# A change to a kernel

A Trainium2 kernel in raw Bass. Each change is traced through the code before it is run; then its result is given, and at the end why.

## The inputs

From the reference program:

~~~python
D_MODEL = 1024
BATCH = 1
SEQ = 512
DEPTH = 1
GRID_W = 64
CTX_LEN = 256
HEAD_DIM = 64
N_Q_HEADS = 8
N_KV_HEADS = 2
Q_PER_KV = N_Q_HEADS // N_KV_HEADS
ATTN_WIDTH = N_Q_HEADS * HEAD_DIM
KV_WIDTH = N_KV_HEADS * HEAD_DIM
WINDOW = 128
BLOCK = 128
ROPE_BASE = 10000.0
ROPE_PAIRS = HEAD_DIM // 4
CONV_WIDTH = D_MODEL // 2
CONV_K = 3
PEER_HEADS = 8
PEER_KEY_DIM = 256
PEER_N_KEYS = 128
PEER_N_EXPERTS = PEER_N_KEYS * PEER_N_KEYS
PEER_TOPK = 16
PEER_CHUNK = 128
N_MOD = 6
EPS = 1e-6
NEG_INF = -1e30
PROJ_SIZES = (ATTN_WIDTH, KV_WIDTH, KV_WIDTH, CONV_WIDTH, CONV_WIDTH, CONV_WIDTH, D_MODEL, D_MODEL)
PROJ_WIDTH = sum(PROJ_SIZES)
PROJ_SPLITS = tuple(int(s) for s in np.cumsum(PROJ_SIZES)[:-1])
KV_START = ATTN_WIDTH
KV_END = ATTN_WIDTH + 2 * KV_WIDTH
DEPTH_2 = 2
CHUNK = 64
N_MIXERS = 2
MLSTM_HEADS = 4
MLSTM_DK = 128
MLSTM_DV = 256
CONV_W = 4
POOL_WINDOWS = (2, 4, 8, 16)
POOL_GROUPS = 4
POOL_GW = D_MODEL // POOL_GROUPS
MEM_LEN = 256
XATTN_HEADS = 4
def setup_inputs(seed=0):
    out = dict(first_inputs(seed))
    for name, value in second_inputs(seed + 1).items():
        if name != "x":
            out[name + "_2"] = value
    return out
def setup_inputs(seed=0):
    import zlib
    import numpy as np
    out = dict(_drawn_inputs(seed))
    spreads = {}
    factors = {'attn_sink': 8.0,
     'final_g': 2.722,
     'mlstm_norm_g_2': 137.648,
     'pool_scale_2': 62.54,
     'mlp_b1_2': 8.0,
     'mlp_b2_2': 6.344}
    for name, (base, spread) in spreads.items():
        noise = np.random.default_rng([zlib.crc32(name.encode()), seed]).standard_normal(out[name].shape)
        drawn = base * np.exp(spread * noise) if base else spread * noise
        out[name] = jnp.asarray(drawn.astype(out[name].dtype))
    for name, factor in factors.items():
        out[name] = (out[name] * factor).astype(out[name].dtype)
    return out
~~~

## The kernel

This version passes the check below. Parts that the changes do not touch are left out, as marked.

~~~python
from contextlib import ExitStack
import concourse.bass as bass
from concourse import mybir
import numpy as np
ALU = mybir.AluOpType
ACT = mybir.ActivationFunctionType
AX = mybir.AxisListType
F32 = mybir.dt.float32
F32R = mybir.dt.float32r
U32 = mybir.dt.uint32
P = 128
D = 1024
KB = D // P
T = 512
TT = T // P
# ... lines 16 to 26 left out
PICKS = 128
UNIT = 32
NPICKS = T // P * PICKS
UNITS = NPICKS // UNIT
EARLY = NPICKS // 2
QUERY_AT, QUERY_EVERY = 4, 7
MEM_AT, MEM_EVERY = 120, 8
H = T // 2
# ... lines 35 to 69 left out
def plan():
# ... lines 71 to 103 left out
    for half in range(2):
        section(f"lstm{half}", [1] * 17)
# ... lines 106 to 116 left out
SECTIONS, DONE, NTILES = plan()
DIRECT = range(SECTIONS["pq2"][0], SECTIONS["lstm1"][0])
# ... lines 119 to 124 left out
def out_banks():
    first, last = SECTIONS["lstm0"][1], SECTIONS["lstm1"][1]
    banks = [o % (2 if first <= o < last else RING) for o in range(len(DONE))]
    return banks, [banks[:o].count(b) for o, b in enumerate(banks)]
OUT_BANK, OUT_TURN = out_banks()
# ... lines 130 to 136 left out
BACK_OF = {kind: j for j, kind in enumerate(BACK_KIND)}
def back_reads():
    pairs = [BACK_KIND[j][0] for j in range(0, BACK_TILES, 2)]
    return [sum(1 if kind else 2 for kind in pairs[p % 2:p + 1:2]) for p in range(len(pairs))]
BACK_READS = back_reads()
# ... lines 142 to 148 stand in the diff
    counts.update({xq + 1: 1, xq + 2: 1, xq + 3: 1, xq + 5: 1, xq + 7: 1, xo + 3: 1, xo + 7.1: 1, xo + 7.3: 1})
    counts.update({mlp + 63.1: 1, mlp + 63.3: 2, mlp + 63.4: 1})
    counts.update({pool: 1, pool + 0.1: 1, pool + 1.1: 2, pool + 1.3: 1})
    counts.update({xq3 + 1: 1, xq3 + 2: 1, xq3 + 3: 1, xq3 + 5: 1, xq3 + 7: 1, xo3 + 3: 1, xo3 + 7.1: 1, xo3 + 7.3: 1})
    left = BACK_TILES - sum(counts.values())
    counts.update({mlp + 5 * j + 8: 1 for j in range(left)})
    assert 0 <= left <= 12
    return [(at, sum(c for a, c in counts.items() if a <= at)) for at in sorted(counts)]
# ... lines 157 to 160 left out
def back_before(at):
    return max([0] + [count for place, count in BACK_PLACES if place < at - 0.01])
# ... lines 163 to 166 left out
def back_loads():
    order, j = [], BACK_RING
    for n in range(DIRECT.stop + RING, NTILES):
        at = n - RING + 0.05 if direct(n - RING) else n - 2 * RING + 2
        while j < BACK_TILES and back_tile_place(j - BACK_RING) < at:
            order.append((n, j))
# ... lines 173 to 177 left out
def last_tiles():
    at, last = -1, []
    for kind, count in DONE:
        at = count - 1 if kind == "tile" else at
# ... lines 182 to 187 stand in the diff
               "xo1": 1.2}
# ... lines 189 to 195 stand in the diff
    ends, at = {first - 1: (EARLY, head)}, 0.0
    def by(at):
        return head + round((NPICKS - head) * at / total)
    for n in range(first, last):
        begin = ends[n - 1][1]
        at += length[n]
# ... lines 202 to 208 stand in the diff
    return PICK_ENDS[n][gap] if n in PICK_ENDS else EARLY if n < SECTIONS["lstm0"][0] else NPICKS
FIRST_DOTS = 18
FIRST_PICKS, SPLIT_PICKS, BACK_PICKS = 96, 474, 490
SLOT_OPENS = {122: 3, 252: 6, 300: 9}
def slot_uses():
    free, slots = [4, 5, 7, 8, 10, 11, 0, 1, 2, 12, 13, 14, 15], []
    for p in range(NPICKS):
        if p == FIRST_PICKS:
            for slot in (10, 11):
                free.remove(slot)
        if p == EARLY:
            free.remove(7)
        if p == SPLIT_PICKS:
            for slot in (12, 13, 14, 15):
                free.remove(slot)
        if p == BACK_PICKS:
            for slot in (0, 1):
# ... lines 226 to 232 stand in the diff
        before.append(last.get(slot))
        uses.append(slots[:p + 1].count(slot))
        last[slot] = p
    return slots, before, uses
SLOT, SLOT_BEFORE, SLOT_USES = slot_uses()
ADD_LAG = 3
def on_dve(p):
    return 336 <= p < 462 and p // 2 % 2 == 1 and p % PICKS < PICKS - 4
ON_PE = [sum(not on_dve(q) for q in range(p)) for p in range(NPICKS + 1)]
ON_DVE = [p - ON_PE[p] for p in range(NPICKS + 1)]
TOP_AT = {u: 2 + 16 * (u - 1) + (6 if u >= UNITS // 2 else 0) for u in range(1, UNITS)}
TOP_UNIT = {at: u for u, at in TOP_AT.items()}
N3 = 6
SEMAPHORES = (
    "tile_done", "early_done", "bank_free0", "bank_free1", "bank_free2", "bank_free3", "w_loaded0", "w_loaded1",
    "w_loaded2", "w_loaded3", "w_split", "consts_in", "tables_in", "vecs_in", "ctx_in", "conds_in", "mod_dot", "mod_in0",
    "mod_in1", "mod_in2", "mod_in3", "x_in", "mod_used", "stored",
    "zeros_set", "w_upper", "values_turned", "values_copied", "summed", "stats_read",
# ... lines 251 to 257 stand in the diff
    "rows_ready", "decay_turned", "floor_read", "max_spread", "lstm_weighted",
    "qk_ready", "head_rms_read", "decay_copied", "decay_arg", "floor_spread",
    "head_squares", "head_rms", "lstm_split", "pool_split", "back_loaded0", "back_loaded1", "back_loaded2", "back_loaded3",
# ... lines 261 to 264 left out
    "conv_in", "best_ready", "best_exp", "mem_in", "peer_added",
# ... lines 266 to 268 left out
def build(nc, a, out):
    ctx = ExitStack()
    with ctx:
        def sb(name, shape, dt=F32):
            return ctx.enter_context(nc.sbuf_tensor(name, shape, dt))
        sems = {name: ctx.enter_context(nc.semaphore(name)) for name in SEMAPHORES}
        def sem(name):
            return sems[name]
# ... lines 277 to 299 left out
        slots_all = placed("slots", [P, 8, 2 * D], split_at)
        xhi_h, xlo_h, yhi_h, ylo_h = (placed(name, [P, KB, H], split_at + 4 * (8192 + 2048 * j), F32R)
                                      for j, name in enumerate(("xhi_h", "xlo_h", "yhi_h", "ylo_h")))
# ... lines 303 to 309 left out
        psum = ctx.enter_context(nc.psum_tensor("psum", [P, 8, 512], F32))
        def const(name, rows=P):
            at, n = _CONST[name]
            return consts[0:rows, at:at + n]
        def vec(name, j, rows=P):
# ... lines 315 to 318 left out
        ident, ones = const("ident"), const("ones")
# ... lines 320 to 357 left out
        bests = [const("perm")[:, 32 * j:32 * j + 32] for j in range(4)]
        rank = const("iota")[:, 0:TOPK]
        shifts, totals = small[:, 44:46], small[:, 46:48]
        indices = const("cos").bitcast(U32)
        gates = const("sin")
        slots = [slots_all[:, j, :] for j in range(6)] + [flat_acc[:, 2048:4096]] + [slots_all[:, j, :] for j in (6, 7)]
        slots += [ar(6144, 2 * D), ar(8320, 2 * D), ar(8320 + 2 * D, 2 * D)]
        slots += [split_slots[:, j, :] for j in range(4)]
        def peer_tokens(t, r, half):
            place = slots[SLOT[PICKS * t + PICKS - 1]][:, r * D:(r + 1) * D]
            return place[:, half * T:(half + 1) * T]
# ... lines 369 to 382 left out
        lv = tiles_of(4096, TT, D)
        row_sum = lk[:, :, H:T]
# ... lines 385 to 389 left out
        frow, mrow = const("cos", 4)[:, 0:H], const("sin", 4)[:, 0:H]
# ... lines 391 to 396 left out
        def unit(u):
            m, g, qt = u // 8, u // 4 % 2, u % 4
            return m, g, qt, max(0, qt - 1), min(TT - 1, qt + 1)
        def bank(b):
            return psum[:, b, :]
# ... lines 402 to 412 stand in the diff
            return SECTIONS[f"conv{i}"][1]
        def attn_product(u):
            if u < 10:
# ... lines 416 to 423 left out
        def wide(b, n):
            return psum[:, b:b + (n + 511) // 512, :].rearrange("p b n -> p (b n)")[:, 0:n]
# ... lines 426 to 432 left out
        def wait_back_read(eng, p):
            eng.wait_ge(back_free[p % 2], BACK_READS[p])
# ... lines 435 to 439 left out
        def first_tile(section):
            return SECTIONS[section][0]
        def wait_product(eng, o, shift=0):
            kind, count = DONE[o]
            eng.wait_ge(tile_done if kind == "tile" else early_done, count + shift)
        def wait_bank(eng, o, shift=0):
            if OUT_TURN[o]:
                eng.wait_ge(bank_free[OUT_BANK[o]], OUT_TURN[o] + shift)
        def free(ins, o):
            ins.then_inc(bank_free[OUT_BANK[o]], 1)
        def wait_read(eng, o, shift=0):
            eng.wait_ge(bank_free[OUT_BANK[o]], OUT_TURN[o] + 1 + shift)
# ... lines 452 to 488 left out
        def _(sp):
# ... lines 490 to 534 left out
            for slot in (0, 1):
                last = max(p for p in range(NPICKS) if SLOT[p] == slot)
                assert not on_dve(last) and last < NPICKS - 1
                sp.wait_ge(sem("pick_used"), ON_PE[last] + 1)
# ... lines 539 to 548 left out
            for half in range(2):
                for k in range(KB):
                    sp.wait_ge(sem("affine_done"), 8 * (3 + 2 * N3 + half) + k + 1)
# ... lines 552 to 555 left out
        def _(pool):
# ... lines 557 to 559 left out
            def gather(p):
                if p % UNIT == 0:
                    pool.wait_ge(sem("picked"), p // UNIT + 1)
                slot, q = SLOT[p], SLOT_BEFORE[p]
                if q is None and (slot < 3 or slot >= 12):
                    pool.wait_ge(tile_done, n)
                elif q is None and slot == 3:
                    pool.wait_ge(tile_done, first_tile("memk"))
                    pool.wait_ge(sem("tokens_copied"), 2 * TT)
                elif q is None and slot == 10:
                    pool.wait_ge(sem("tokens_copied"), TT)
# ... lines 571 to 579 left out
                ).then_inc(sem(f"experts_in{slot}"), 16)
            def slot_left(q):
                if q % PICKS == PICKS - 1:
                    pool.wait_ge(sem("peer_turned"), 2 * (q // PICKS) + 2)
                elif on_dve(q):
                    pool.wait_ge(sem("pick_added"), ON_DVE[q] + 1)
                else:
                    pool.wait_ge(sem("pick_used"), ON_PE[q] + 1)
# ... lines 588 to 598 left out
        def _(pe):
# ... lines 600 to 644 left out
            def norm_sums(ni, cols=T, mean=False, w=work, means=True):
                pe.wait_ge(sem("summed"), 8 * (ni + 1))
# ... lines 647 to 725 left out
            def attn_scores(u):
                m, g, qt, lo, hi = unit(u)
                rows = slice(64 * g, 64 * g + 64)
# ... lines 729 to 748 left out
            def attn_values(u):
                m, g, qt, lo, hi = unit(u)
                rows = slice(64 * g, 64 * g + 64)
# ... lines 752 to 830 left out
            def turn_later(i):
                t, half = i // 2, i % 2
                pe.wait_ge(sem("tokens_copied"), TT + i)
                for k in range(4):
                    mm = pe.transpose(bank(4)[:, k * P:(k + 1) * P], later[:, 4 * half + k, t * P:(t + 1) * P], ident)
# ... lines 836 to 846 left out
            def expert_sum(p):
# ... lines 848 to 851 left out
                t, c = p // PICKS, p % PICKS
                if c == 0:
                    pe.wait_ge(sem("peer_added"), 8 * t) if t else pe.wait_ge(sem("tokens_copied"), TT)
                if p == 0:
                    pe.wait_ge(sem("key_scores_copied"), HP)
                pe.wait_ge(sem("diagonal"), p + 1)
                v = slots[SLOT[p]][:, D:2 * D]
                for half in range(2):
                    mm = pe.matmul(bank(6 + half), diag(p), v[:, half * T:(half + 1) * T], start=(c == 0),
                                   stop=(c == PICKS - 1))
                mm.then_inc(sem("pick_used"), 1)
            def expert_pair(p):
                t, c = p // PICKS, p % PICKS
                if c == 1 and peer_bank(t - 1) == 6:
                    pe.wait_ge(sem("peer_added"), 8 * t)
                pe.wait_ge(sem("diagonal"), ON_PE[p] + 1)
                for half in range(2):
                    for q in (p - 1, p):
                        for r in range(2):
                            rows = slice(64 * r, 64 * r + 64)
                            to = 64 * (r ^ (q % 2))
                            mm = pe.matmul(psum[to:to + 64, 4 + 2 * r + half, :], diag(q)[rows, :],
                                           slots[SLOT[q]][rows, D + half * T:D + (half + 1) * T], start=(c == 1),
                                           stop=(c == PICKS - 1))
                        if half:
# ... lines 877 to 884 stand in the diff
                    for k in range(4):
                        f = slice(k * P, (k + 1) * P)
                        if t < TT // 2:
                            mm = pe.transpose(bank(peer_bank(t) + half)[:, f], peer_tokens(t, 0, half)[:, f], ident)
# ... lines 889 to 898 stand in the diff
                if m >= 2:
                    pe.wait_ge(sem("values_copied"), turned + m - 1)
                turn_values(src[:, m % 2, :], tiles, bank(at + m % 2))
            n, o = SECTIONS["memk"]
            for p in range(EARLY):
                expert_sum(p)
                if p % PICKS == PICKS - 1:
                    turn_peer(p // PICKS)
                m, at = (p - QUERY_AT) // QUERY_EVERY, (p - QUERY_AT) % QUERY_EVERY
                if 0 <= m < HP and at == 0:
                    linear(first_tile("pq2") + m, query_out(HP + m), lambda k: later[:, k, :], None, H)
# ... lines 910 to 914 left out
                if 0 <= m < 2 * KB and at == 0:
                    if m == 0:
                        pe.wait_ge(sem("mem_in"), 16)
                        pe.wait_ge(sem("key_scores_copied"), 2 * HP)
                        pe.wait_ge(sem("tokens_copied"), 2 * TT)
# ... lines 920 to 922 left out
            pe.wait_ge(sem("values_copied"), 10)
            summed = EARLY
            def sum_picks(n, more=0):
# ... lines 926 to 931 stand in the diff
                back_tiles(n)
            backed = 0
            def back_tile(j):
                kind, f = BACK_KIND[j]
# ... lines 936 to 942 stand in the diff
                if kind:
                    pe.wait_ge(sem("back_hidden"), 8 * (f // 8 + 1))
                for k in range(KB):
# ... lines 946 to 948 left out
            def back_tiles(at):
                nonlocal backed
                while backed < back_by(at):
                    back_tile(backed)
                    backed += 1
# ... lines 954 to 959 left out
            def gap_picks(section):
                last = first_tile(section) - 1
                sum_picks(last, picks_by(last, True) - picks_by(last) - 2)
            def half_linear(n, o, xs):
                linear(n, o, *xs, H)
                sum_picks(n)
            def half_linear_group(half, n, outs, ni):
                ready = (sem(f"split{ni}"), 0) if half else (sem("affine_done"), 8 * ni)
                linear_group(n, outs, ready, *x_of(half), H)
# ... lines 969 to 974 stand in the diff
                    half_linear(n + m, o + m, x_of(half))
                    if m > 9:
                        turn_copied(m - 10, o + 9, wh, HT, turned, side(half))
# ... lines 978 to 980 left out
                for t in range(HT):
                    mm = pe.transpose(bank(side(half))[:, 4 * t:4 * t + 4], arow[:, t * P:(t + 1) * P],
                                      const("ident", 4)[:, 0:4])
                mm.then_inc(sem("decay_turned"), 1)
            def half_lstm_core(half):
# ... lines 986 to 1000 left out
                for h in range(4):
                    oo = o + (firsts + 5) * h
                    pick = const("ident", 4)[:, h:h + 1].broadcast_to((4, P))
# ... lines 1004 to 1161 left out
            def half_pool(half):
                n, o = SECTIONS[f"pool{half}"]
                for m in range(KB):
                    if m in (2, 6):
                        back_tiles(n - 1 + 0.4 if m == 2 else n + 0.1)
# ... lines 1167 to 1177 left out
                    if m % 4 == 3:
                        sum_picks(n + m // 4)
            def norm(ni, n, mean=True):
                back_tiles(n + 0.1)
                norm_sums(ni, H, mean=mean, w=wh)
                back_tiles(n + 0.2)
                norm_spread(ni, H)
                back_tiles(n + 0.3)
            sum_picks(first_tile("lstm0") - 1, 6)
            for half in range(2):
                ni = 3 + N3 * half
                norm(ni, first_tile(f"lstm{half}") - 1, mean=False)
                sum_picks(first_tile(f"lstm{half}") - 1, NPICKS)
                half_lstm_in(half)
                half_lstm_core(half)
                for layer in range(2):
# ... lines 1194 to 1197 left out
                    norm(ni, first_tile(section) - 1)
# ... lines 1199 to 1201 left out
                    section = f"mlp{2 * half}" if layer == 0 else ("lstm1", "mlp3")[half]
                    if half or layer == 0:
                        norm(ni, first_tile(section) - 1)
# ... lines 1205 to 1210 stand in the diff
                        ni += 1
                        norm(ni, first_tile(f"pool{half}") - 1)
                        gap_picks(f"pool{half}")
# ... lines 1214 to 1217 left out
        def _(act):
            step = Steps(act, "act_step")
            def upper_after(n, turn=0):
# ... lines 1221 to 1224 left out
                if n == DIRECT.stop:
                    act.wait_ge(sem("pick_used"), ON_PE[SPLIT_PICKS])
                    act.wait_ge(sem("pick_added"), ON_DVE[SPLIT_PICKS])
# ... lines 1228 to 1230 left out
                act.activation(whi[:, s, :, :].rearrange("p k n -> p (k n)"), w32[:, s, :], ACT.Copy)\
                    .then_inc(sem("w_upper"), 1)
            def squares(ni, src, cols=T, ready=None, w=work, also=None):
                for k in range(KB):
                    if ready is not None:
                        ready(k)
                    if k >= 2:
                        act.wait_ge(sem("summed"), 8 * ni + k - 1)
# ... lines 1239 to 1245 left out
            def affine(ni, scale, bias, dst, cols=T, last=None, between=None, order=range(KB), w=work):
                for i, k in enumerate(order):
# ... lines 1248 to 1253 left out
                    act.activation(to, src, ACT.Identity, scale=scale(k), bias=b)\
                        .then_inc(sem("affine_done") if last is None else last, 1)
# ... lines 1256 to 1270 left out
            act.activation(cond_row, cond_rows[0], ACT.Copy).then_inc(sem("cond_ready"), 1)
# ... lines 1272 to 1300 left out
            def copy_values():
                act.wait_ge(sem("values_turned"), 1)
                act.activation(v_tok.rearrange("p t n -> p (t n)"), bank(7), ACT.Copy).then_inc(sem("values_copied"), 1)
# ... lines 1304 to 1316 left out
            def attn_copy(u):
# ... lines 1318 to 1322 left out
                act.activation(probsT[:, 0:w], wide(6, 640)[:, 0:w], ACT.Copy).then_inc(sem("turned_copied"), 1)
# ... lines 1324 to 1382 left out
            def tokens_copy(i, src):
                t, half = i // 2, i % 2
                act.wait_ge(sem("tokens_turned"), i + 1)
                act.activation(tokens[:, t, half * T:(half + 1) * T], src, ACT.Copy).then_inc(sem("tokens_copied"), 1)
# ... lines 1387 to 1404 left out
            def expert_weight(p):
                c = p % (2 * UNIT)
                act.wait_ge(sem("dotted"), p + 1)
# ... lines 1408 to 1411 left out
                act.activation(weights[:, c:c + 1], gelus[:, c:c + 1], ACT.Copy, scale=gates[:, p:p + 1])\
                    .then_inc(sem("weighed"), 1)
                if not on_dve(p):
                    act.wait_ge(sem("weighed"), p + 1)
                    if 2 <= p < EARLY:
                        act.wait_ge(sem("pick_used"), p - 1)
                    elif p >= EARLY + 4:
                        act.wait_ge(sem("pick_used"), ON_PE[p] - 3)
                    act.activation(diag(p), ident if p < EARLY else const("pair"), ACT.Copy, scale=weights[:, c:c + 1])\
                        .then_inc(sem("diagonal"), 1)
                if p - 7 in TOP_UNIT:
                    gates_exp(TOP_UNIT[p - 7])
# ... lines 1424 to 1432 stand in the diff
                               bank(at + m % 2)[:, 0:tiles * P].rearrange("p (t n) -> p t n", t=tiles), ACT.Copy)\
                    .then_inc(sem("values_copied"), 1)
            n, o = SECTIONS["memk"]
            gates_exp(0)
            for p in range(EARLY):
                expert_weight(p)
                if p % PICKS == PICKS - 1:
                    peer_copy(p // PICKS)
# ... lines 1441 to 1448 left out
                if 0 <= m < 4 and at == 6:
                    tokens_copy(TT + m, bank(4))
# ... lines 1451 to 1462 left out
            def weigh_pick(count):
                nonlocal weighted
                for _ in range(count):
                    expert_weight(weighted)
                    if weighted % PICKS == PICKS - 1:
                        peer_copy(weighted // PICKS)
                    weighted += 1
            def weigh_picks(n, gap=False):
                weigh_pick(max(0, picks_by(n, gap) - weighted))
# ... lines 1472 to 1487 left out
            def back_relus(count):
                nonlocal relued
                while 2 * relued + 2 <= count:
                    back_relu(relued)
                    relued += 1
            def half_product(o):
                weigh_picks(LAST_TILE[o])
                back_relus(back_before(LAST_TILE[o]))
                wait_product(act, o)
                return out_bank(o)
            def half_copy(dst, o, cols=H, func=ACT.Copy, **more):
                src = half_product(o)
                free(act.activation(dst, src[:, 0:cols], func, **more), o)
# ... lines 1501 to 1507 left out
            def half_post_norm(half, ni, j, ready, n, also):
                cols = slice(H * half, H * half + H)
                squares(ni, lambda k: acc_h[:, k, :], H, ready=ready, w=wh, also=also)
                first, last = picks_by(n), picks_by(n, True)
                weigh_to(min(first + 1, last))
                root(ni, H)
                if half:
                    back_relus(back_before(n + 0.2))
                def between(k):
                    weigh_to(first + (last - first) * (k + 1) // KB)
                    if half and k == 3:
                        back_relus(back_before(n + 0.4))
                affine(ni, lambda k: vec("ln_g", 8 * j + k), lambda k: vec("ln_b", 8 * j + k),
                       lambda k: xres[:, k, cols], H, w=wh,
                       between=between)
            def half_lstm_in(half):
                n, o = SECTIONS[f"lstm{half}"]
# ... lines 1525 to 1530 stand in the diff
                    act.wait_ge(sem("peer_added"), added + k + 1)
                squares(ni, lambda k: xres[:, k, cols], H, ready=ready, w=wh)
                weigh_picks(n - 1, True)
                root(ni, H)
                affine(ni, lambda k: vec("final", k), None, lambda k: xres[:, k, cols], H, w=wh)
                back_relus(back_before(n - 1 + 0.2))
# ... lines 1537 to 1556 left out
                free(act.activation(frow, out_bank(o + 8)[32:36, 0:H], ACT.Identity,
# ... lines 1558 to 1635 left out
            def back_norm(n):
                ni, at = 3 + 2 * N3, n - BACK_NORM
                if 4 <= at < 20 and at % 2 == 0:
                    k = (at - 4) // 2
                    wait_back_read(act, BACK_OF[(1, 24 + k)] // 2)
                    if k >= 2:
                        act.wait_ge(sem("summed"), 8 * ni + k - 1)
# ... lines 1643 to 1703 left out
        def _(dve):
# ... lines 1705 to 1718 left out
            def add_square(ni, k, cols=T, w=work):
                dve.wait_ge(sem("squared"), 8 * ni + k + 1)
                if k:
                    dve.wait_ge(sem("summed"), 8 * ni + k)
                    ins = dve.tensor_tensor(w[:, 5, 0:cols], w[:, 5, 0:cols], w[:, k % 2, 0:cols], ALU.add)
                else:
                    ins = dve.tensor_copy(w[:, 5, 0:cols], w[:, k % 2, 0:cols])
                ins.then_inc(sem("summed"), 1)
# ... lines 1727 to 1752 left out
            def normalise(ni, src, cols=T, mean=False, at=None, w=work):
                def centre(k):
                    step(dve.tensor_tensor(src(k), src(k), bank(norm_bank(ni))[:, 0:cols], ALU.subtract))
                if mean:
                    dve.wait_ge(sem("mean_spread"), ni - 3 if ni < 3 + N3 else ni - 4)
# ... lines 1758 to 1850 left out
            for i in range(5):
# ... lines 1852 to 1857 left out
                dve.tensor_tensor(dst, work[:, 2, :], work[:, 3, :], ALU.add).then_inc(sem("rotated"), 1)
# ... lines 1859 to 1897 left out
            def attn_split(u):
                m, g, qt, lo, hi = unit(u)
                rows = slice(64 * g, 64 * g + 64)
# ... lines 1901 to 2011 left out
            def pick_experts(u, s):
# ... lines 2013 to 2030 left out
                step(dve.tensor_reduce(top_v[:, 32 * s:32 * s + 32], look3, AX.X, ALU.add))
                step.settle()
                if s:
                    step(dve.scalar_tensor_tensor(top_v[:, 0:32], top_v[:, 0:32], float(KEYS), top_v[:, 32:64],
                                                  ALU.mult, ALU.add))
# ... lines 2036 to 2047 left out
            def expert_dot(p):
                c = p % (2 * UNIT)
                dve.wait_ge(sem(f"experts_in{SLOT[p]}"), 16 * SLOT_USES[p])
                u = slots[SLOT[p]][:, 0:D]
                if p == 0:
                    dve.wait_ge(sem("tokens_copied"), TT)
                else:
                    dve.wait_ge(sem("dotted"), p)
                if p == EARLY:
                    dve.wait_ge(sem("tokens_copied"), 2 * TT)
                if p >= 2 * UNIT:
                    dve.wait_ge(sem("gelu_ready"), p - 2 * UNIT + 1)
                dve.scalar_tensor_tensor(u, u, 1.0, tokens[:, p // PICKS, :], ALU.mult, ALU.mult,
                                         accum_out=inner[:, c:c + 1]).then_inc(sem("dotted"), 1)
                if p >= EARLY and on_dve(p - ADD_LAG):
                    add_row(p - ADD_LAG)
                for u, at in TOP_AT.items():
                    for i, work_on in enumerate((top_keys, top_pairs, pick_experts)):
# ... lines 2066 to 2070 left out
            def add_row(p):
                c = p % (2 * UNIT)
                row = slots[SLOT[p]][:, D:2 * D].rearrange("p (a n) -> p a n", n=H)
# ... lines 2074 to 2085 stand in the diff
                        dve.wait_ge(sem("peer_turned"), 2 * t + k // 4 + 1)
                    x = xres[:, k, t * P:(t + 1) * P]
                    dve.scalar_tensor_tensor(x, bank(peer_bank(t) + k // 4)[:, (k % 4) * P:(k % 4 + 1) * P],
                                             mod[:, 40 + k, 0:1], x, ALU.mult, ALU.add)\
                        .then_inc(sem("peer_added"), 1)
            dve.tensor_copy(identr, ident).then_inc(sem("ident_ready"), 1)
            n = first_tile("pq")
# ... lines 2093 to 2109 left out
            for p in range(EARLY):
                expert_dot(p)
                m, at = (p - MEM_AT) // MEM_EVERY, (p - MEM_AT) % MEM_EVERY
                if 0 <= m < 2 * KB and at == 4:
                    lower_after(first_tile("memk") + m)
                if p == PICKS + 1:
                    add_peer(0)
            dotted = EARLY
            def dot_pick(count):
# ... lines 2119 to 2124 stand in the diff
            def dot_picks(n):
                dot_pick(max(0, min(picks_by(n + 1), picks_by(n) + 2) - dotted))
            def dot_gap(n):
                dot_pick(max(0, min(NPICKS, picks_by(n, True) + 2) - dotted))
            collected = 0
            def back_collect(p):
# ... lines 2131 to 2140 left out
                dve.tensor_tensor(two, two, bank(6 + p % 2), ALU.add).then_inc(back_free[p % 2], 1)
# ... lines 2142 to 2146 left out
            def back_norm(n):
                nonlocal back_scale
                ni, at = 3 + 2 * N3, n - BACK_NORM
# ... lines 2150 to 2161 left out
            def half_product(o):
                dot_picks(LAST_TILE[o])
                back_collects(back_before(LAST_TILE[o]))
                wait_product(dve, o)
                return out_bank(o)
            def half_wait_read(o):
                dot_picks(LAST_TILE[o])
                back_collects(back_before(LAST_TILE[o]))
                wait_read(dve, o)
            def half_residual(half, ni, n, o):
                cols = slice(H * half, H * half + H)
                for k in range(KB):
                    src = half_product(o + k)
                    free(dve.scalar_tensor_tensor(acc_h[:, k, :], xres[:, k, cols], ALPHA, src[:, 0:H], ALU.mult,
                                                  ALU.add), o + k)
# ... lines 2177 to 2183 left out
            def dot_to(p):
                dot_pick(max(0, min(NPICKS, p) - dotted))
            def half_post_norm(half, ni, n):
                cols = slice(H * half, H * half + H)
                first, more = picks_by(n) + 2, picks_by(n, True) - picks_by(n)
                dot_to(first + min(1, more))
                statistics(ni, LN_EPS, H, mean=True)
                lower_after(n)
                if half:
                    back_collects(back_before(n + 0.2))
                dot_to(first + min(2, more))
                normal = normalise(ni, lambda k: acc_h[:, k, :], H, mean=True, w=wh)
                def scale(k):
                    normal(k)
                    dot_to(first + more * (k + 1) // KB)
                    if half and k == 4:
                        back_collects(back_before(n + 0.4))
                if ni == 6 + N3 * half:
                    pool_mixer(half, ni, scale)
                elif half == 0 or ni == 4 + 2 * N3:
# ... lines 2204 to 2223 left out
            def half_lstm_in(half):
                n, o = SECTIONS[f"lstm{half}"]
                ni = 3 + N3 * half
                cols = slice(H * half, H * half + H)
# ... lines 2228 to 2233 stand in the diff
                        dot_pick(1)
                    add_square(ni, k, H, wh)
                statistics(ni, EPS, H)
# ... lines 2237 to 2245 left out
                for m in range(8):
# ... lines 2247 to 2257 left out
                    for tap in (1, 2, 3):
                        ins = dve.scalar_tensor_tensor(y, lraw[:, m % 2, tap:tap + H], vec("mconv", 8 * tap + m), y,
                                                       ALU.mult, ALU.add)
                        if tap < 3:
                            step(ins)
                            step.settle()
# ... lines 2264 to 2269 stand in the diff
                step(dve.tensor_tensor(arow, arow, mrow, ALU.subtract))
                step.settle()
                step(dve.tensor_tensor_scan(frow, const("ones", 4)[:, 0:1].broadcast_to((4, H)), arow, 0.0, ALU.mult,
                                            ALU.add))
                step.settle()
                if half:
                    step(dve.tensor_scalar(frow, frow, carry[:, 0:1], None, ALU.add))
# ... lines 2277 to 2288 left out
                step(dve.tensor_tensor(frow, frow, mrow, ALU.add))
# ... lines 2290 to 2297 left out
            def half_lstm_core(half):
# ... lines 2299 to 2301 left out
                def head_stats(h):
                    st = stats[0][:, 0:HT]
                    dve.wait_ge(sem("head_rms"), 4 * half + h + 1)
                    dve.tensor_scalar(st, bank(side(half))[:, 0:HT], 1.0 / 256, LN_EPS, ALU.mult, ALU.add)\
# ... lines 2306 to 2323 left out
                for h in range(4):
# ... lines 2325 to 2327 left out
                    def decay_arg(st):
# ... lines 2329 to 2331 left out
                        dve.tensor_scalar(wh[:, 2 + i % 2, c], bank(side(half))[:, c], acol[:, 4 * st + h:4 * st + h + 1], 0.0,
                                          ALU.add, ALU.min).then_inc(sem("decay_arg"), 1)
                    decay_arg(0)
                    for st in range(sts):
# ... lines 2336 to 2345 left out
                        ins = dve.scalar_tensor_tensor(wh[:, 4 + st, c], scores[:, c], 128 ** -0.5,
# ... lines 2347 to 2353 left out
                        if st >= HT * half:
                            d = slice(s_cols(half, st), s_cols(half, st) + P)
                            ins = dve.tensor_tensor(wh[:, 4 + st, d], wh[:, 4 + st, d], const("utri"), ALU.mult)
# ... lines 2357 to 2496 left out
            def half_pool(half):
# ... lines 2498 to 2500 left out
                for k in range(KB):
# ... lines 2502 to 2504 left out
                    dve.scalar_tensor_tensor(acc_h[:, k, :], xres[:, k, cols], ALPHA, acc_h[:, k, :], ALU.mult,
                                             ALU.add).then_inc(sem("pool_added"), 1)
# ... lines 2507 to 2523 left out
def shape_constants():
    parts = {"ident": np.eye(P), "ones": np.ones((P, P)), "iota": np.tile(np.arange(P), (P, 1))}
# ... lines 2526 to 2534 left out
    before = np.where(r[None, :] >= r[:, None], 0.0, NEG)
    after = np.where(r[None, :] <= r[:, None], 0.0, NEG)
# ... lines 2537 to 2544 left out
    parts["pair"] = np.tile(np.eye(64), (2, 1))
# ... lines 2546 to 2582 left out
    for half in range(2):
# ... lines 2584 to 2629 left out
~~~

## The check

Each version is built for the chip and then run in the instruction-level simulator with its race detector on. The run must end, and the outputs must be finite and agree with the reference within bounds. A version can fail by a data race, a semaphore race, a deadlock, NaN or inf, wrong values, a read of memory that it has not written, or a refusal by the build. The simulator fills memory that was never written with NaN and refuses most reads of bytes that still belong to an earlier tile. The race detector takes semaphore waits and drains, with what follows from them, as order. Queue order serves between TensorE's matmuls and transposes, except in the row-tile case below; on another engine it does not order a compute instruction's write after an earlier compute instruction's read, whatever the distance. It also counts as data races, when nothing orders them, two engines on one PSUM bank and 32-partition quadrant, reads included; two matmuls from different row tiles of one tiling mode into one bank and quadrant; and two Pool instructions in which different Q7 cores both read or both write the same 16 partitions, the cores being counted from each operand's start partition. A wait on an engine's compute instruction covers its earlier compute instructions. Most reads of SBUF or PSUM bytes last written under another tensor's name are refused, padding included.

## Change 1, to the kernel above

~~~diff
--- before.py
+++ after.py
@@ -142,7 +142,7 @@
 def back_places():
     lstm, core, lout, xq, xo, mlp, pool, xq3, xo3, mlp3 = (
         SECTIONS[name][0] for name in ("lstm1", "core1", "lout1", "xq2", "xo2", "mlp2", "pool1", "xq3", "xo3", "mlp3"))
-    counts = {lstm - 1 + 0.1: 2, lstm - 1 + 0.3: 1}
+    counts = {lstm - 1 + 0.02: 2, lstm - 1 + 0.1: 2, lstm - 1 + 0.3: 1}
     counts.update({lstm + m: 1 for m in (1, 2, 3, 4, 5, 6, 7, 9, 11, 13, 16)})
     counts.update({core + m: 1 for m in range(8)})
     counts.update({lout + 3: 1, lout + 4: 1, lout + 6: 1, lout + 7.1: 1, lout + 7.3: 1})
@@ -182,6 +182,7 @@
         last.append(at)
     return last
 LAST_TILE = last_tiles()
+LAST_GAP = 5
 def pick_ends():
     first, last = SECTIONS["lstm0"][0], SECTIONS["lstm1"][0]
     weights = {"lstm0": 1.7, "core0": 2.4, "lout0": 1.2, "xq0": 1.6, "xo0": 1.2, "mlp0": 0.95, "pool0": 2.0, "xq1": 1.7,
@@ -189,7 +190,7 @@
     names = list(weights) + ["lstm1"]
     length = {n: weights[a] for a, b in zip(names, names[1:]) for n in range(SECTIONS[a][0], SECTIONS[b][0])}
     gaps = {SECTIONS["lout0"][0] + 7: 3.5, SECTIONS["pool0"][0] + 1: 3.5, SECTIONS["mlp0"][0] + 63: 8,
-            SECTIONS["xo0"][0] + 7: 3.5}
+            SECTIONS["xo0"][0] + 7: 3.5, last - 1: LAST_GAP}
     groups = [first, SECTIONS["xq0"][0], SECTIONS["mlp0"][0], SECTIONS["xq1"][0]]
     total = sum(length.values()) + sum(gaps.values())
     head = EARLY + 10
@@ -202,7 +203,7 @@
         end = begin if n in groups else by(at)
         at += gaps.get(n, 0)
         ends[n] = (end, by(at) if n in gaps else end)
-    assert ends[last - 1][1] == NPICKS
+    assert ends[last - 1][1] == NPICKS and ends[last - 1][0] < NPICKS
     return ends
 PICK_ENDS = pick_ends()
 def picks_by(n, gap=False):
@@ -226,7 +227,7 @@
                 free.remove(slot)
         if p in SLOT_OPENS:
             free.insert(0, SLOT_OPENS[p])
-        slots.append(free.pop(0))
+        slots.append(free.pop(next(i for i, slot in enumerate(free) if slot >= 4) if p == NPICKS - 1 else 0))
         free.append(slots[-1])
     before, uses, last = [], [], {}
     for p, slot in enumerate(slots):
@@ -251,7 +252,7 @@
     "sums_ready", "cond_ready", "split1", "split0", "rotated", "swapped", "scores_read", "scores_ready",
     "probs_ready", "turned_copied", "turned", "conv_split", "merge_split", "keys_in", "key_scores_copied",
     "key_scores", "later_tokens", "split2", "tokens_turned", "tokens_copied", "picked", "gates_ready", "dotted", "gelu_ready", "weighed",
-    "diagonal", "pick_used", "pick_added", "peer_copied", "peer_turned", "experts_in0", "experts_in1", "experts_in2",
+    "diagonal", "pick_used", "pick_added", "peer_copied", "peer_merged", "peer_turned", "experts_in0", "experts_in1", "experts_in2",
     "experts_in3", "experts_in4", "experts_in5", "experts_in6", "experts_in7", "experts_in8", "experts_in9", "experts_in10", "experts_in11",
     "experts_in12", "experts_in13", "experts_in14", "experts_in15",
     "ident_ready",
@@ -402,11 +403,11 @@
         def out_bank(o):
             return bank(OUT_BANK[o])
         def back_out(j):
-            return psum[:, 6 + j // 2 % 2, j % 2 * H:j % 2 * H + H]
+            return psum[:, (0 if j < 4 else 6) + j // 2 % 2, j % 2 * H:j % 2 * H + H]
         def side(half):
             return 2 if half == 0 else 4
         def peer_bank(t):
-            return 2 if t in (1, 2) else 6
+            return (6, 2, 2, 4)[t]
         def norm_bank(ni):
             return 2 if 3 <= ni < 3 + N3 else 4
         def conv_out(i):
@@ -877,8 +878,8 @@
                             mm.then_inc(sem("pick_used"), 1)
             def turn_peer(t):
                 if t >= TT // 2:
-                    pe.wait_ge(sem("pick_added"), ON_DVE[PICKS * t + PICKS])
                     pe.wait_ge(sem("peer_copied"), 4 * t)
+                    pe.wait_ge(sem("peer_merged"), 4 * (t - 1))
                 for half in range(2):
                     if t < TT // 2:
                         pe.wait_ge(sem("peer_copied"), 2 * t + half + 1)
@@ -889,10 +890,8 @@
                             continue
                         for r in range(2):
                             c = k * P + 64 * r
-                            pe.matmul(bank(peer_bank(t) + half)[:, c:c + 64], peer_tokens(t, r, half)[:, f], const("pair"),
-                                      start=True, stop=False)
-                            mm = pe.matmul(bank(peer_bank(t) + half)[:, c:c + 64], row_sum[:, 2 * half + k // 2, k % 2 * P:k % 2 * P + P],
-                                           ident[:, 64 * r:64 * r + 64], start=False, stop=True)
+                            mm = pe.matmul(bank(peer_bank(t) + half)[:, c:c + 64], peer_tokens(t, r, half)[:, f],
+                                           const("pair"), start=True, stop=True)
                     mm.then_inc(sem("peer_turned"), 1)
             def turn_copied(m, o, src, tiles, turned, at=4):
                 wait_read(pe, o + m)
@@ -926,6 +925,8 @@
                 nonlocal summed
                 while summed < min(picks_by(n) + more, picks_by(n, True)):
                     expert_sum(summed)
+                    if summed == NPICKS - 1:
+                        back_tiles(n + 0.02)
                     if summed % PICKS == PICKS - 1:
                         turn_peer(summed // PICKS)
                     summed += 1
@@ -936,7 +937,8 @@
                 s = j % BACK_RING
                 if j == 0:
                     pe.wait_ge(sem("affine_done"), 8 * (3 + N3))
-                    pe.wait_ge(sem("peer_added"), 8 * TT)
+                    for q in range(2):
+                        wait_bank(pe, next(o for o in range(SECTIONS["lstm1"][1], len(DONE)) if OUT_BANK[o] == q))
                 pe.wait_ge(back_loaded[s], 16 * (j // BACK_RING + 1))
                 if j >= 4 and j % 2 == 0:
                     wait_back_read(pe, j // 2 - 2)
@@ -969,6 +971,9 @@
             def half_lstm_in(half):
                 n, o = SECTIONS[f"lstm{half}"]
                 turned = 10 + 8 * half
+                if half:
+                    wait_back_read(pe, 0)
+                    wait_back_read(pe, 1)
                 half_linear_group(half, n, range(o, o + 2), 3 + N3 * half)
                 sum_picks(n + 1)
                 for m in range(2, 17):
@@ -1205,6 +1210,7 @@
                     else:
                         norm_sums(ni, H, mean=True, w=wh)
                         norm_spread(ni, H)
+                        sum_picks(first_tile("lstm1") - 1, NPICKS)
                     if layer == 0:
                         gap_picks(section)
                         half_mlp(half)
@@ -1424,9 +1430,11 @@
             def peer_copy(t):
                 act.wait_ge(sem("pick_used"), ON_PE[PICKS * (t + 1)])
                 for r in range(1 if t < TT // 2 else 2):
+                    rows = slice(0, P) if t < TT // 2 else slice(64 * (1 - r), 64 * (1 - r) + 64)
                     for half in range(2):
                         src = bank(6 + half) if t < TT // 2 else bank(4 + 2 * r + half)
-                        act.activation(peer_tokens(t, r, half), src, ACT.Copy).then_inc(sem("peer_copied"), 1)
+                        act.activation(peer_tokens(t, r, half)[rows, :], src[rows, :], ACT.Copy)\
+                            .then_inc(sem("peer_copied"), 1)
             def turn_back(m, dst, tiles, turned, at=4):
                 act.wait_ge(sem("values_turned"), turned + m + 1)
                 act.activation(dst[:, :, m * P:(m + 1) * P],
@@ -1525,6 +1533,8 @@
                 ni, turned = 3 + N3 * half, 10 + 8 * half
                 cols = slice(H * half, H * half + H)
                 added = 8 * (HT * half + HT - 1)
+                if half:
+                    back_relus(back_before(n - 1 + 0.05))
                 def ready(k):
                     if half == 0:
                         weigh_pick(2 if k == 0 else 1)
@@ -2074,12 +2084,22 @@
                 dve.wait_ge(sem("weighed"), p + 1)
                 if not any(on_dve(q) for q in range(p - p % PICKS, p)):
                     if p >= 3 * PICKS:
-                        dve.wait_ge(sem("peer_turned"), 6)
+                        dve.wait_ge(sem("peer_merged"), 4)
                     ins = dve.tensor_scalar(row_sum, row, weights[:, c:c + 1], None, ALU.mult)
                 else:
                     dve.wait_ge(sem("pick_added"), ON_DVE[p])
                     ins = dve.scalar_tensor_tensor(row_sum, row, weights[:, c:c + 1], row_sum, ALU.mult, ALU.add)
                 ins.then_inc(sem("pick_added"), 1)
+            def merge_rows(t):
+                dve.wait_ge(sem("pick_used"), ON_PE[PICKS * (t + 1)])
+                dve.wait_ge(sem("pick_added"), ON_DVE[PICKS * (t + 1)])
+                for half in range(2):
+                    for r in range(2):
+                        rows = slice(64 * r, 64 * r + 64)
+                        dve.tensor_tensor(peer_tokens(t, r, half)[rows, :].rearrange("p (a n) -> p a n", n=H),
+                                          bank(4 + 2 * r + half)[rows, :].rearrange("p (a n) -> p a n", n=H),
+                                          row_sum[rows, 2 * half:2 * half + 2, :], ALU.add)\
+                            .then_inc(sem("peer_merged"), 1)
             def add_peer(t):
                 for k in range(KB):
                     if k % 4 == 0:
@@ -2119,6 +2139,8 @@
                 nonlocal dotted
                 for _ in range(count):
                     expert_dot(dotted)
+                    if dotted == 3 * PICKS:
+                        merge_rows(2)
                     if dotted % PICKS == 3:
                         add_peer(dotted // PICKS - 1)
                     dotted += 1
@@ -2228,6 +2250,7 @@
                 if half == 0:
                     dot_pick(4)
                 else:
+                    merge_rows(TT - 1)
                     add_peer(TT - 1)
                 for k in range(KB):
                     if half == 0:
@@ -2264,6 +2287,7 @@
                         else:
                             ins.then_inc(sem("lconv_done"), 1)
                     lower_after(n + m)
+                dot_pick(max(0, picks_by(n + 8) - dotted))
                 dve.wait_ge(sem("gate_rows"), half + 1)
                 step(dve.tensor_scalar(arow, frow, 0.0, None, ALU.min))
                 step.settle()
~~~

### Trace

1. Hunks in order.
- `back_places`: two back tiles at `lstm - 1 + 0.02`, so `left` drops by 2.
- `LAST_GAP`: tile `last - 1` gets a gap, and the assert changes.
- `slot_uses`: pick 511 takes a slot >= 4.
- New semaphore `peer_merged`.
- `back_out`: j < 4 goes to banks 0 and 1. `peer_bank(3)` becomes 4.
- `turn_peer`: waits on `peer_merged`, with one matmul per (k, r).
- `sum_picks`: back tiles before the last turn.
- `back_tile(0)`: two `wait_bank` calls replace `peer_added`.
- PE `half_lstm_in(1)`: two `wait_back_read`.
- Early `sum_picks(..., NPICKS)` after the last half-0 norm.
- `peer_copy`: 64 rows only for t >= 2.
- ACT `half_lstm_in(1)`: an early relu.
- `add_row`: waits on `peer_merged` 4.
- `merge_rows` added, called after dot 384 and in `half_lstm_in(1)`. A catch-up `dot_pick` before `gate_rows`.

2. Is the assert `0 <= left <= 12` kept? The old printed counts are 3 + 11 + 8 + 5 + 8 + 4 + 5 + 8 = 52. `BACK_TILES` is in left-out lines. `(1, 24 + k)` and `8 * (f // 8 + 1)` suggest 32 + 32 = 64, so `left` goes from 12 to 10.

3. Merge arithmetic. `expert_pair` writes `psum[to:to + 64, 4 + 2 * r + half]`, both 64-row halves of banks 4 to 7. For r = 0 ACT copies rows 64–127 of banks 4 and 5; for r = 1, rows 0–63 of banks 6 and 7. DVE takes rows 0–63 of banks 4 and 5, then 64–127 of 6 and 7. All 128 rows of `peer_tokens(t, r, half)` are written. `const("pair")` sums rows j and j + 64 into column 64r + j. The old second matmul put row_sum partition 64r + j there, and DVE now adds that partition into row 64r + j. The values agree.

4. Do ACT and DVE collide on a bank? In banks 4 and 5 ACT holds quadrants 2, 3 and DVE 0, 1; in 6 and 7 it is reversed. The Trainium skill's PSUM page says different quadrants of one bank may be accessed together. The SBUF rows are disjoint too. `merge_rows` has one PSUM and one SBUF input, fp32, [64, 2, 256] on each side: legal.

5. Counts. `peer_copied`: t = 0, 1 give 2 each, t = 2 gives 4 (total 8 = 4·2), t = 3 reaches 12. `peer_merged`: 4, then 8, against `4 * (t - 1)`. Removing PE's `pick_added` wait is covered by `dve.wait_ge(sem("pick_added"), ON_DVE[PICKS * (t + 1)])` inside the merge.

6. Overwriting of `row_sum`: PE no longer reads it. The first t = 3 row is pick 386, added at dot 389, and waits `peer_merged` 4. The slot of pick 383 is refilled after `peer_turned` 6, which follows both copy and merge.

7. Could `merge_rows(2)` deadlock? It runs after dot 384, needs pick 383 used, and PE then blocks in `turn_peer(2)` until it is done. Taking eight tiles per 8-wide section and core, 64 for `mlp0`, 2 for `pool0`: total length near 191.6, 246 picks, rate about 1.28. After the `xo0` gap the count is about 378, then in `mlp0` 378 (group start), 380, 381, 383, 384, 385. At the tile with 384 the next gives 385, so `min(picks_by(n + 1), picks_by(n) + 2)` = 385 and pick 384 is dotted there, where PE and ACT also handle 383. In `mlp0` the step is about 1.22 a tile, so the count does not sit flat at 384. The exact section lengths are unseen; a jump from 383 to 385 would delay DVE one tile, while PE still has the other output bank.

8. End of half 0. Five units are about 6 picks, so `picks_by` ends near 506 and 512 with the gap. DVE dots 509 before the statistics, then 510, then the rest by k = 7. ACT weighs 506 before the root and the rest in `between`. PE sums after `norm_spread`. Pick 511's slot was last used around 504 to 506, at the latest by pair (506, 507), whose weights come by about k = 2. No cycle.

9. Early back tiles. PE finishes pair (510, 511), then `back_tile(0)` waits `affine_done` 72. If `between(7)` precedes the last affine, `peer_copy(3)` needs only `pick_used`, already issued by PE, so ACT goes on to 72. Banks 0 and 1: the `wait_bank` calls demand every earlier `bank_free`. The dropped `peer_added` wait guarded bank 6, used next by j = 4; `turn_peer(3)`, before it on PE, waits `peer_copied` 12 and `peer_merged` 8, all readers of 6 and 7.

10. Bank 4 for `turn_peer(3)`: its readers are covered by the same waits. `norm_bank(9)` is also 4, but `norm_sums` waits `summed` 80, from `add_square` instructions that follow `add_peer(3)` on DVE. Row tiles: the pair matmuls keep r = 0 in banks 4, 5 and r = 1 in 6, 7, and the turn's full-height matmuls come after the waits.

11. `wait_back_read(pe, 0)` and `(pe, 1)` before the lstm1 products. Tiles 0, 1 come at 0.02, tiles 2, 3 at 0.1 in `norm`. ACT relus pair 0 at 0.05, pair 1 at `back_before(n - 1 + 0.2)`, after an affine needing only PE's finished norm. Two reads per kind-0 pair fit one relu per tile. `back_relu` is left out; whether it addresses through `back_out` is not printed. The printed `bank(6 + p % 2)` is the kind-1 accumulation.

12. The early relu while `peer_tokens(3)` is live: where the hidden buffer lies is not printed. The slot rule keeps pick 511 out of 0 to 3, and the relu follows PE's back tiles, hence all picks' uses. `add_peer(3)` writes xres columns 384–511, back tiles read half 0.

13. The catch-up `dot_pick(picks_by(n + 8) - dotted)` adds at most a pick or two in half 0 and none in half 1.

14. No fault is found in printed lines. Riskiest is the mutual wait of `merge_rows(2)` and `turn_peer(2)`, closed by the lead in `dot_picks`, here one pick (385 against 384); for the new PSUM reads, `pe.wait_ge(sem("peer_merged"), 4 * (t - 1))` closes the reuse. The forecast is a pass, with doubt left on unseen `back_relu` addressing and the pick schedule.

Verdict before the run: it passes the check (chance of passing: 72 in 100).

### Result

The version passed the check.

## Why change 1 passed

A near version deadlocked:

~~~text
DeadlockException: Deadlock detected!
simulate(): machine quiescent with 48 timeline(s) still parked — deadlock:
  core 0 I-18505: parked on SemWait { wait: SyncWait { sync_type: semaphore, id: 152, ant_name: Some("dotted"), wait_mode: sem_ge_imm, wait_value: Some(286), wait_reg: None }, receive_overhead_ns: 8 }
  core 0 I-1918: parked on SemWait { wait: SyncWait { sync_type: semaphore, id: 156, ant_name: Some("pick_used"), wait_mode: sem_ge_imm, wait_value: Some(285), wait_reg: None }, receive_overhead_ns: 8 }
[cut]
~~~

From that version to this one:

~~~diff
--- before.py
+++ after.py
@@ -143,5 +143,5 @@
     lstm, core, lout, xq, xo, mlp, pool, xq3, xo3, mlp3 = (
         SECTIONS[name][0] for name in ("lstm1", "core1", "lout1", "xq2", "xo2", "mlp2", "pool1", "xq3", "xo3", "mlp3"))
-    counts = {lstm - 1 + 0.02: 2, lstm - 1 + 0.1: 2, lstm - 1 + 0.3: 2}
+    counts = {lstm - 1 + 0.02: 2, lstm - 1 + 0.1: 2, lstm - 1 + 0.3: 1}
     counts.update({lstm + m: 1 for m in (1, 2, 3, 4, 5, 6, 7, 9, 11, 13, 16)})
     counts.update({core + m: 1 for m in range(8)})
@@ -228,5 +228,5 @@
         if p in SLOT_OPENS:
             free.insert(0, SLOT_OPENS[p])
-        slots.append(free.pop(0))
+        slots.append(free.pop(next(i for i, slot in enumerate(free) if slot >= 4) if p == NPICKS - 1 else 0))
         free.append(slots[-1])
     before, uses, last = [], [], {}
@@ -2210,6 +2210,4 @@
                 first, more = picks_by(n) + 2, picks_by(n, True) - picks_by(n)
                 dot_to(first + min(1, more))
-                if ni == 2 + N3:
-                    merge_rows(TT - 1)
                 statistics(ni, LN_EPS, H, mean=True)
                 lower_after(n)
@@ -2253,4 +2251,5 @@
                     dot_pick(4)
                 else:
+                    merge_rows(TT - 1)
                     add_peer(TT - 1)
                 for k in range(KB):
@@ -2289,4 +2288,5 @@
                             ins.then_inc(sem("lconv_done"), 1)
                     lower_after(n + m)
+                dot_pick(max(0, picks_by(n + 8) - dotted))
                 dve.wait_ge(sem("gate_rows"), half + 1)
                 step(dve.tensor_scalar(arow, frow, 0.0, None, ALU.min))
~~~

The tightest place is the `gate_rows` wait on DVE in `half_lstm_in(0)`. ACT produces `frow` from `out_bank(o + 8)`; its `half_product` first runs `weigh_picks(LAST_TILE[o])`, up to `picks_by(n + 8)`.

With eight-wide sections assumed where the lengths are unseen, the weights sum to 168.1 and the gaps to 23.5, so `total` is 191.6 and `head` is 266. Then `picks_by(n + 7)` = 266 + round(246 · 13.6 / 191.6) = 283 and `picks_by(n + 8)` = 266 + round(246 · 15.3 / 191.6) = 286. At tile n + 7 `dot_picks` stops at min(286, 283 + 2) = 285, but ACT must weigh pick 285, which waits `dotted` 286. Without `LAST_GAP` the total is 186.6, `picks_by(n + 7)` is 284, and the same rule reaches 286. The new gap's rounding therefore takes away the one pick that protected the old kernel.

The line `dot_pick(max(0, picks_by(n + 8) - dotted))` restores it. The near version lacks it, and its message shows a parked wait for `dotted` 286. The parked `pick_used` 285 likely is Pool's `slot_left(284)`, because pair 284/285 never completes. The other differing lines act on pick 511 or on the end of half 0 and later, far from pick 285. The rule comes from the code and the message.

On a chip. No chip run of this version is shown, and a pass in the simulator leaves that open.

The trace in hindsight. The forecast was right, but the trace did not reach the riskiest point. Step 13 met the deciding line and noted only that it "adds at most a pick or two in half 0"; recounted, it adds one (286 − 285). It never asked what the `gate_rows` wait needs, so the deadlock that the line prevents was not tested. Step 14 named the `merge_rows(2)` and `turn_peer(2)` pair as riskiest; the near run stopped earlier, at pick 285.

One figure is false. Step 8 has ACT weigh 506 before the root, but with `first` = 506 the printed `weigh_to(min(first + 1, last))` makes it 507; DVE has dotted 509 by then, so the conclusion stands. Step 2 rests on a guessed `BACK_TILES`, steps 7 and 8 on guessed section lengths, steps 11 and 12 on the unseen `back_relu`. The pass settles those doubts for the simulator.

To carry over. When a change alters a rounded work schedule shared by two engines, recompute both counts at every place where one engine blocks on the other, here the picks dotted before `gate_rows` against the picks weighed before `frow`.
